# A change to a kernel

A Trainium2 kernel in raw Bass. Each change is traced through the code before it is run; then its result is given, and at the end why.

## The inputs

From the reference program:

~~~python
D_MODEL = 1024
BATCH = 1
SEQ = 512
DEPTH = 2
DEC_BATCH = 8
DEC_SEQ = 1
PAST_LEN = 2048
PAGE_SIZE = 128
N_META = 16
N_HEADS = 8
HEAD_DIM = 64
N_KV_HEADS = 4
GROUP = N_HEADS // N_KV_HEADS
ROT_DIM = HEAD_DIM // 4
ROPE_THETA = 500000.0
ATT_W = N_HEADS * HEAD_DIM
KV_W = N_KV_HEADS * HEAD_DIM
N_IDX_HEADS = 8
IDX_DIM = 64
IDX_ROT_DIM = IDX_DIM // 4
IDX_W_SCALE = (N_IDX_HEADS * IDX_DIM) ** -0.5
TOPK_MAX = 256
QBLOCK = 128
N_REC_HEADS = 4
REC_KEY_DIM = 128
REC_VAL_DIM = 128
REC_W = N_REC_HEADS * REC_KEY_DIM
REC_V = N_REC_HEADS * REC_VAL_DIM
REC_CHUNK = 64
D_FF = -(-8 * D_MODEL // (3 * 256)) * 256
EPS = 1e-6
SPLIT_SIZES = (ATT_W, KV_W, KV_W, N_IDX_HEADS * IDX_DIM, IDX_DIM, N_IDX_HEADS,
               REC_W, REC_W, REC_V, REC_V, D_MODEL, D_MODEL)
D_IN = sum(SPLIT_SIZES)
kernel_name = "meta_dsa_hgrn2_gated_hybrid_step"
_drawn_inputs = setup_inputs
def setup_inputs(seed: int = 0) -> dict:
    key = jax.random.key(seed)
    ks = jax.random.split(key, 24)
    f32 = jnp.float32
    n_pages = PAST_LEN // PAGE_SIZE
    n_pool = (DEC_BATCH * n_pages * 5) // 4
    def nrm(k, shape, scale):
        return jax.random.normal(k, shape, f32) * scale
    def gain(k, shape):
        return 1.0 + 0.01 * jax.random.normal(k, shape, f32)
    page_table = jax.random.permutation(ks[7], n_pool)[:DEC_BATCH * n_pages].reshape(DEC_BATCH, n_pages).astype(jnp.int32)
    return {
        "x_prompt": nrm(ks[0], (BATCH, SEQ, D_MODEL), 1.0),
        "x_sample": nrm(ks[1], (DEC_BATCH, DEC_SEQ, D_MODEL), 1.0),
        "cache_k": nrm(ks[2], (DEPTH, n_pool, PAGE_SIZE, N_KV_HEADS, HEAD_DIM), 1.0),
        "cache_v": nrm(ks[3], (DEPTH, n_pool, PAGE_SIZE, N_KV_HEADS, HEAD_DIM), 1.0),
        "cache_idx_k": nrm(ks[4], (DEPTH, n_pool, PAGE_SIZE, IDX_DIM), 1.0),
        "state_rec": nrm(ks[5], (DEPTH, DEC_BATCH, N_REC_HEADS, REC_KEY_DIM, REC_VAL_DIM), 0.5),
        "page_table": page_table,
        "meta_tokens": nrm(ks[6], (N_META, D_MODEL), 1.0),
        "w_in": nrm(ks[8], (DEPTH, D_MODEL, D_IN), D_MODEL ** -0.5),
        "norm_mix": gain(ks[9], (DEPTH, D_MODEL)),
        "q_norm": gain(ks[10], (DEPTH, HEAD_DIM)),
        "k_norm": gain(ks[11], (DEPTH, HEAD_DIM)),
        "lb_raw": nrm(ks[12], (DEPTH, REC_W), 0.1),
        "rec_norm": gain(ks[13], (DEPTH, REC_VAL_DIM)),
        "w_pa": nrm(ks[14], (DEPTH, ATT_W, D_MODEL), ATT_W ** -0.5),
        "w_pb": nrm(ks[15], (DEPTH, REC_V, D_MODEL), REC_V ** -0.5),
        "w_o": nrm(ks[16], (DEPTH, D_MODEL, D_MODEL), D_MODEL ** -0.5),
        "norm_ffn": gain(ks[17], (DEPTH, D_MODEL)),
        "w_gu": nrm(ks[18], (DEPTH, D_MODEL, 2 * D_FF), D_MODEL ** -0.5),
        "w_down": nrm(ks[19], (DEPTH, D_FF, D_MODEL), D_FF ** -0.5),
    }
def setup_inputs(seed=0):
    import zlib
    import numpy as np
    out = dict(_drawn_inputs(seed))
    spreads = {}
    factors = {'norm_mix': 4.014, 'q_norm': 8.0, 'k_norm': 5.218, 'rec_norm': 8.0, 'norm_ffn': 4.936}
    for name, (base, spread) in spreads.items():
        noise = np.random.default_rng([zlib.crc32(name.encode()), seed]).standard_normal(out[name].shape)
        drawn = base * np.exp(spread * noise) if base else spread * noise
        out[name] = __import__('jax').numpy.asarray(drawn.astype(out[name].dtype))
    for name, factor in factors.items():
        out[name] = (out[name] * factor).astype(out[name].dtype)
    return out
~~~

## The kernel

This version passes the check below. Parts that the changes do not touch are left out, as marked.

~~~python
def constants():
    import numpy as np
    P, T, TP = 128, 536, 528
    parts, where, at = [], {}, 0
    def add(name, a):
        nonlocal at
        full = np.zeros((P, a.shape[1]), np.float32)
        full[: a.shape[0]] = a
        where[name] = (at, a.shape[0], a.shape[1])
        parts.append(full)
        at += a.shape[1]
    i = np.arange(P)
# ... lines 13 to 49 left out
        half = 64 >> lev
# ... lines 51 to 54 left out
def build(nc, t, out):
# ... lines 56 to 60 left out
    ds = bass.ds
    P = 128
    DEPTH, DM, DFF = 2, 1024, 2816
    NP, NB = 512, 8
    META = 16
    TP = NP + META
    T = TP + NB
    HT = T // 2
    KT = DM // P
    NPOOL, PAGE, PAGES, PAST = 160, 128, 16, 2048
    TOPK_P, TOPK_S = 128, 256
# ... lines 72 to 77 left out
    SC_AT = [0, 0, 256, 640, 1152]
    COUNT = 1000
    HALVES = [64, 32, 16, 8, 4, 2, 1]
    A_TILES = [12, 8, 9, 10, 11, 4, 5, 6, 7, 0, 1, 2, 3]
    UA, UB, UC, UP, UO = 0, 16, 32, 48, 64
    HID = [12, 10]
    UG = [72, 112]
    UD = [96, 132]
    UNITS = 148
    OA, OB, OC, OP, OO = 0, 14, 30, 46, 62
    OG = [70, 102]
    OD = [94, 122]
    OUTS = 130
# ... lines 91 to 131 left out
    with ctx:
        def sb(name, shape, dt=f32):
            return ctx.enter_context(nc.sbuf_tensor(name, shape, dt))
        def sem(name):
            return ctx.enter_context(nc.semaphore(name))
        x = sb("x", [P, KT, T])
        normed = sb("normed", [P, 2, KT, T], f32r)
        raw = [sb(f"raw{i}", [P, 8, P]) for i in range(4)]
        w_hi = [sb(f"w_hi{i}", [P, 8, P], f32r) for i in range(2)]
# ... lines 141 to 149 stand in the diff
        pages_i = sb("pages_i", [P, 1], i32)
# ... lines 151 to 156 left out
        top8, top8b = top8_pair[:, 0, :], top8_pair[:, 1, :]
# ... lines 158 to 187 left out
        def place(name, shape, offset, dt=f32):
            n = 1
            for d in shape[1:]:
                n *= d
            n *= 1 if dt == u8 else 4
            assert offset + n <= size, (name, offset + n, size)
            return nc.alloc_sbuf_tensor_at(name, shape, dt, offset=base + offset)
        TB = T * 4
        A = place("proj_att", [P, 13, T], 0)
        PB0 = 29248
        B = place("proj_rec", [P, 16, T], PB0)
# ... lines 199 to 201 left out
        o = PB0 + 16 * TB
        tok = place("tok", [P, 5, 584], o); o_tok = o; o += 5 * 584 * 4
        k_dup = place("k_dup", [P, 2, T], o); o += 2 * TB
        sc = place("sc", [P, 1680], o); o_sc = o; o += 1680 * 4
# ... lines 206 to 211 stand in the diff
        code = place("code", [P, 129], o_p)
# ... lines 213 to 215 left out
        lists = place("lists", [P, 137], o_p + 4 * 544)
# ... lines 217 to 223 left out
        sq = place("sq", [P, 2, T], o_v)
        std = place("std", [P, T], o_v + 2 * TB)
        tmp = place("tmp", [P, 2, T], o_v + 3 * TB)
# ... lines 227 to 234 left out
        gate_out = place("gate_out", [P, 2, T], o_v + 3 * TB)
# ... lines 236 to 249 left out
        silu = place("silu", [P, T], 24 * TB)
# ... lines 251 to 254 left out
        acc = [ctx.enter_context(nc.psum_tensor(f"acc{i}", [P, 2, 512], f32)) for i in range(2)]
        work = [ctx.enter_context(nc.psum_tensor(f"work{i}", [P, 1024], f32)) for i in range(2)]
        def gate_in(e):
            return normed[:, 0, 2 * e:2 * e + 2, :].bitcast(f32)
        def pair(w):
            return w[:, :].rearrange("p (a b) -> p a b", a=2)[:, :, 0:HT]
        def halves(ap):
            return ap.rearrange("p (a b) -> p a b", a=2)
        def C(name, rows=None):
            at, r, c = where[name]
            return cst[0:(rows or r), at:at + c]
# ... lines 266 to 268 left out
        taken = [sem(f"taken{i}") for i in range(2)]
        filled = [sem(f"filled{i}") for i in range(2)]
        drained = [sem(f"drained{i}") for i in range(2)]
        qk_filled = [sem(f"qk_filled{i}") for i in range(2)]
# ... lines 273 to 286 stand in the diff
            eng.wait_ge(S[name], L * per + n)
        def hold(eng):
            eng.sem_inc(S["held"], 1)
        def slot_of(item):
            return ITEM[item] % 2
        def wait_filled(eng, L, item):
            eng.wait_ge(filled[ITEM[item] % 2], L * (ITEMS // 2) + ITEM[item] // 2 + 1)
            return work[ITEM[item] % 2][:, :]
        def wait_drained(eng, L, item):
            eng.wait_ge(drained[ITEM[item] % 2], L * (ITEMS // 2) + ITEM[item] // 2 + 2)
        class Order:
# ... lines 298 to 302 left out
            def settle(self):
                self.eng.wait_ge(self.s, self.L * self.per + self.n)
# ... lines 305 to 307 left out
        def wait_unit(eng, L, u):
            eng.wait_ge(unit_done, L * UNITS + u + 3)
        def take(ins, o):
            ins.then_inc(taken[o % 2], 1)
# ... lines 312 to 319 left out
        def _(sync):
# ... lines 321 to 325 left out
            sync.sem_inc(S["x_updated"], 1)
# ... lines 327 to 336 left out
            sync.dma_start(cst[:, :], csts[:, 0:t["resident"]]).then_inc(S["loads_ready"], 16)
# ... lines 338 to 343 stand in the diff
                    sync.dma_start(params[:, l, at:at + n], src.rearrange("(k p) -> p k", p=P),
                                   allow_slow_non_contiguous=True).then_inc(S["loads_ready"], 16)
                for at, src in ((16, t["q_norm"][l]), (17, t["k_norm"][l])):
                    for half in range(2):
                        sync.dma_start(params[64 * half:64 * half + 64, l, at:at + 1],
                                       src.rearrange("(p o) -> p o", o=1)).then_inc(S["loads_ready"], 16)
            with sync.Fori(0, DEPTH) as L:
                def load(u, q, slot, src, kt):
                    sync.wait_ge(hi_done, L * UNITS + u + 1)
                    sync.wait_ge(lo_done, L * UNITS + u + 1)
                    if isinstance(u, int):
                        hold(sync)
                    sync.dma_start(raw[slot][:, 0:kt, :], src).then_inc(raw_ready[slot], 16)
# ... lines 357 to 364 stand in the diff
                    load(n, n // 4, n % 4, cols(t["w_in"], tile * P), KT)
                for n in range(13, 16):
                    sync.wait_ge(lo_done, L * UNITS + n + 1)
# ... lines 368 to 457 left out
        def _(pool):
            pool.wait_ge(S["par_ready"], 1)
            with pool.Fori(0, DEPTH) as L:
                def rest(u, slot, kt):
                    s = slot % 2
                    pool.wait_ge(hi_done, L * UNITS + u + 5)
                    pool.tensor_tensor(w_lo[s][:, 0:kt, :], raw[slot][:, 0:kt, :], w_hi[s][:, 0:kt, :].bitcast(f32),
                                       ALU.subtract).then_inc(lo_done, 1)
# ... lines 466 to 521 left out
                for part in range(2):
# ... lines 523 to 525 left out
                    with pool.Fori(0, 4) as g:
                        for i in range(4):
                            rest(UD[part] + g * 4 + i, i, HID[part] // 2)
        @block.tensor
        def _(pe):
            ident = C("ident")
# ... lines 532 to 538 stand in the diff
                    pe.wait_ge(S["x_ready"], k - 1)
                for j, (r0, n) in enumerate(TILES_ALL):
                    mm = transpose(acc[k % 2][:, :, :].rearrange("p a b -> p (a b)")[:, r0:r0 + n],
                                   x_rows[0:n, j, k * P:(k + 1) * P])
                mm.then_inc(S["x_turned"], 1)
            with pe.Fori(0, DEPTH) as L:
# ... lines 545 to 549 left out
                def unit(u, s, kt, mov, k0, o, q, start=True, stop=True, fresh=None):
                    unit_part(u, s, 0, kt, kt, mov, k0, o, q, start, stop, fresh)
                def unit_part(u, s, k_at, k_end, kt, mov, k0, o, q, start=True, stop=True, fresh=None):
# ... lines 553 to 557 left out
                    for k in range(k_at, k_end):
                        if fresh is not None:
                            wait(pe, "normed_lo", L, NORMS * KT, fresh * KT + k + 1)
                        for w, part in ((w_hi, 0), (w_hi, 1), (w_lo, 0)):
                            for half in range(2):
                                mm = pe.matmul(acc[o][:, half, 0:HT], w[s][:, k, :],
                                               mov[:, part, k0 + k, half * HT:(half + 1) * HT],
                                               start=start and n == 0, stop=stop and n == 3 * kt - 1)
                            n += 1
                    if k_end == kt:
# ... lines 568 to 583 stand in the diff
                        unit(UA + g * 2 + i, i, KT, normed, 0, i, g)
                unit(12, 0, KT, normed, 0, 0, 6)
                pe.drain().then_inc(unit_done, 3)
# ... lines 587 to 899 left out
                hold(pe)
# ... lines 901 to 908 stand in the diff
                        for i in range(2):
                            unit(UG[part] + g * 2 + i, i, KT, normed, 0, i, OG[part] // 2 + g)
                    kt = HID[part] // 2
                    wait(pe, "hid_lo", L, 22, 12 if part == 0 else 22)
                    wait(pe, "hid_hi", L, 22, 12 if part == 0 else 22)
# ... lines 914 to 929 left out
        def _(act):
            for k in range(KT):
# ... lines 932 to 975 stand in the diff
                        act.wait_ge(taken[0], L * (OUTS // 2) + 8)
                        act.wait_ge(taken[1], L * (OUTS // 2) + 8)
                    if m >= 2:
                        wait_filled(act, L, ("sumsq", order[m - 2]))
                    act.activation(sq[:, m % 2, :], A[:, order[m], :], ACT.Square).then_inc(S["qk_squares"], 1)
                qk_square(0)
                qk_square(1)
                for m, n in enumerate(order):
                    if m >= 1:
                        wait(act, "qk_normed", L, 6, m)
                    drain_to(halves(std[:, :]), ("sumsq", n), ACT.Sqrt, pair(work[slot_of(("sumsq", n))]),
                             scale=1.0 / 64, bias=eps[:, 0:1])
# ... lines 988 to 1012 left out
                split(UB, 0, UB // 4)
# ... lines 1014 to 1024 stand in the diff
                        m = (j - 1) * 8 + h
# ... lines 1026 to 1028 left out
                        drain_to(relu_buf(m, n, w), ("dots", j, h), ACT.Relu, work[slot_of(("dots", j, h))][0:n, 0:w])
                        if m >= 4 and m % 4 == 0:
                            rec_unit(m // 4 - 1)
# ... lines 1032 to 1047 stand in the diff
                        n, w = TILES[j][1], WIDTH[j]
# ... lines 1049 to 1100 left out
                for c, (r0, n) in enumerate(TILES):
                    for h in range(4):
                        act.activation(X1[:, h, r0:r0 + n], B[:, 4 + h, r0:r0 + n], ACT.Exp, scale=-1.0,
                                       bias=B[:, 4 + h, r0 + n - 1:r0 + n]).then_inc(S["k_exp"], 1)
# ... lines 1105 to 1120 left out
                for h in range(4):
                    if h >= 2:
                        wait(act, "rec_f", L, 4, h - 1)
                    drain_to(halves(rec_std[h % 2]), ("rec_sumsq", h), ACT.Sqrt, pair(work[slot_of(("rec_sumsq", h))]),
                             scale=1.0 / P, bias=eps[:, 0:1])
# ... lines 1126 to 1141 left out
                with act.Fori(0, KT // 2 - 1) as g:
                    for e in range(2):
                        merged_high(g, e)
# ... lines 1145 to 1170 stand in the diff
                act.wait_ge(filled[j % 2], DEPTH * (ITEMS // 2) + j // 2 + 1)
                if j >= 2:
                    act.wait_ge(S[f"y_stored{j % 2}"], 16 * (j // 2))
                else:
                    act.wait_ge(unit_done, DEPTH * UNITS + 2)
                act.activation(y_rows[0:n, j % 2, :], work[j % 2][0:n, :], ACT.Copy).then_inc(S["y_ready"], 1)
# ... lines 1177 to 1179 left out
        def _(vec):
            TT, TS, STT = vec.tensor_tensor, vec.tensor_scalar, vec.scalar_tensor_tensor
            vec.sem_inc(S["topk"], 1)
            vec.memset(eps[:, :], EPS).then_inc(S["setup"], 1)
# ... lines 1184 to 1195 stand in the diff
                TT(lb_tmp[:, l, :], raws[:, l, :], lb_tmp[:, 4, :], ALU.subtract).then_inc(S["setup"], 1)
            vec.wait_ge(S["setup"], 6)
            vec.drain().then_inc(S["masks_ready"], 1)
            vec.wait_ge(S["bounds_exp"], 1)
            TT(lb_tmp[:, 4, :], lb_tmp[:, 2, :], lb_tmp[:, 3, :], ALU.add).then_inc(S["setup"], 1)
            vec.wait_ge(S["setup"], 7)
            vec.reciprocal(lb_tmp[:, 5, :], lb_tmp[:, 4, :]).then_inc(S["setup"], 1)
            vec.wait_ge(S["setup"], 8)
            for l in range(2):
                TT(lb_tmp[:, l, :], lb_tmp[:, 2 + l, :], lb_tmp[:, 5, :], ALU.mult).then_inc(S["setup"], 1)
            vec.wait_ge(S["setup"], 10)
            TT(params[:, 0, 19:23], lb_tmp[:, 0, :], lb_tmp[:, 0, :], ALU.subtract).then_inc(S["setup"], 1)
            TT(lb_tmp[:, 4, :], lb_tmp[:, 0, :], lb_tmp[:, 1, :], ALU.add).then_inc(S["setup"], 1)
# ... lines 1209 to 1215 stand in the diff
            vec.wait_ge(S["setup"], 15)
# ... lines 1217 to 1253 stand in the diff
                    if m >= 2:
                        wait(vec, "roped", L, 11, m - 1)
                    drain_ins(TT(halves(tmp[0:rows, m % 2, :]), pair(ps)[0:rows], halves(rope[0:rows, 1, :]), ALU.mult),
                              ("rope", n))
                vec.wait_ge(S["rope_landed"], L * 16 + 16)
                for m, n in enumerate((12, 8, 9, 10, 11)):
                    rope_tile(n, m)
                def qk_norm(m):
# ... lines 1262 to 1265 left out
                    gain = par[:, 17:18] if n >= 4 else par[:, 16:17]
# ... lines 1267 to 1276 left out
                for p0 in (0, 64):
                    dst = q_idx[p0:p0 + 64, p0:p0 + 64].rearrange("p (b i s) -> p b i s", i=4, s=2)
# ... lines 1279 to 1311 left out
                vec.tensor_reduce(new_score[:, :], new_tmp[:, :], AX.X, ALU.add).then_inc(S["index_done"], 1)
# ... lines 1313 to 1319 left out
                    vec.tensor_reduce(sc_page[:, r * 16:r * 16 + 16], buf, AX.X, ALU.add).then_inc(S["index_done"], 1)
# ... lines 1321 to 1331 left out
                def decide(m):
# ... lines 1333 to 1335 left out
                    vo.settle()
                    hold(vec)
                    vo(vec.copy_predicated(limit[:, :], enough[:, :], trial[:, :]))
# ... lines 1339 to 1344 stand in the diff
                    dst = sc[0:n, SC_AT[j]:SC_AT[j] + w]
                    for h in range(8):
# ... lines 1347 to 1351 left out
                        else:
                            wait(vec, "dots_done", L, 32, m)
                            ins = STT(dst, relu_buf(m, n, w), wh, dst, ALU.mult, ALU.add)
                        ins.then_inc(S["dots_done"], 1)
# ... lines 1356 to 1361 stand in the diff
                    vo(TT(tail, tail, C("causal")[0:n, 0:w - r0], ALU.add))
                vo.settle()
# ... lines 1364 to 1369 left out
                vo(vec.tensor_tensor_scan(rank[:, :], C("ones")[:, 0:1].broadcast_to((P, 129)), equal[:, :], 0.0,
                                          ALU.mult, ALU.add))
# ... lines 1372 to 1384 left out
                vo(STT(unpicked[:, :], above[:, P:P + 1], 0.5, C("last_page"), ALU.is_lt, ALU.mult))
                vo(TT(code[:, :], code[:, :], above[:, :], ALU.mult))
# ... lines 1387 to 1400 stand in the diff
                vo.settle()
                for half in range(2):
                    vo(TS(slot_d[:, half, :], C("iota")[:, 0:P], first_slot[:, 0:1], float(half * P), ALU.subtract, ALU.add))
# ... lines 1404 to 1408 left out
                vo.settle()
                wait_drained(vec, L, "starts")
                for half in range(2):
# ... lines 1412 to 1423 stand in the diff
                        hold(vec)
# ... lines 1425 to 1429 left out
                        hold(vec)
# ... lines 1431 to 1436 stand in the diff
                    vo(TS(d1, d1, PICKED, NEG, ALU.is_gt, ALU.mult))
# ... lines 1438 to 1487 left out
                for r in range(4):
                    ps = wait_filled(vec, L, ("sel_dots", r))
                    dst = sel_s[:, :, :].rearrange("p a (b c) -> p (a b) c", c=8)[:, 4 * r:4 * r + 4, :]
# ... lines 1491 to 1525 left out
                for s in range(2):
                    for side in range(2):
                        src = (sel_o[:, :, :, :] if side == s else pso)[64 * side:64 * side + 64, :, :, 2 * s + side]
                        vec.tensor_copy(A[64 * side:64 * side + 64, s:4:2, TP:T], src).then_inc(S["att_ready"], 1)
# ... lines 1530 to 1535 stand in the diff
                    wait(vec, "forget", L, 9, 2 * h + 1)
                    TS(K[:, h, :], B[:, 4 + h, :], -1.0, 1.0, ALU.mult, ALU.add).then_inc(S["forget"], 1)
# ... lines 1538 to 1543 left out
                        vec.tensor_tensor_scan(lf, C("ones")[:, 0:n], lf, 0.0, ALU.mult, ALU.add)\
# ... lines 1545 to 1629 left out
                with vec.Fori(0, KT // 2) as g:
                    for e in range(2):
# ... lines 1632 to 1638 left out
                        vec.wait_ge(taken[1], L * (OUTS // 2) + OP // 2 + g * 2 + e + 2)
                        TT(mix[:, 0, :], mix[:, 0, :], mix[:, 1, :], ALU.add).then_inc(S["mixed"], 1)
                        vec.wait_ge(S["merged_hi"], L * 8 + g * 2 + e + 1)
                        TT(merged[:, 1, ds(g * 2 + e, 1), :].rearrange("p a t -> p (a t)"), mix[:, 0, :],
                           merged[:, 0, ds(g * 2 + e, 1), :].rearrange("p a t -> p (a t)").bitcast(f32), ALU.subtract)\
# ... lines 1644 to 1660 stand in the diff
                        vec.wait_ge(taken[1], L * (OUTS // 2) + OG[part] // 2 + g + 2)
                        TT(hidden[:, 1, ds(g, 1), :].rearrange("p a t -> p (a t)"), act_f[:, :],
                           hidden[:, 0, ds(g, 1), :].rearrange("p a t -> p (a t)").bitcast(f32), ALU.subtract)\
# ... lines 1664 to 1681 stand in the diff
         (2, 8, 1, 256), (2, 8, 1, 256), (2, 8, 1, 64), (2, 8, 4, 128, 128)]
# ... lines 1683 to 1705 left out
~~~

## The check

Each version is built for the chip and then run in the instruction-level simulator with its race detector on. The run must end, and the outputs must be finite and agree with the reference within bounds. A version can fail by a data race, a semaphore race, a deadlock, NaN or inf, wrong values, a read of memory that it has not written, or a refusal by the build. The simulator fills memory that was never written with NaN and refuses most reads of bytes that still belong to an earlier tile.

## Change 1, to the kernel above

~~~diff
--- before.py
+++ after.py
@@ -141,9 +141,9 @@
         w_lo = [sb(f"w_lo{i}", [P, 8, P], f32r) for i in range(2)]
         cst = sb("cst", [P, t["resident"]])
         level_mask = sb("level_mask", [P, 8, P], u8)
-        params = sb("params", [P, DEPTH, 27])
+        params = sb("params", [P, DEPTH + 1, 27])
         par = sb("par", [P, 27])
-        lb_tmp = sb("lb_tmp", [P, 6, 4])
+        mix_gain = sb("mix_gain", [P, KT])
         eps = sb("eps", [P, 1])
         state = sb("state", [P, 4, P])
         last_decay = sb("last_decay", [P, 4, 5])
@@ -206,6 +206,8 @@
         ki_dup = place("ki_dup", [P, T], o); o_ss = o; o += TB
         o += 7200
         o_v = o
+        lb_tmp = place("lb_tmp", [P, 6, 4], o_tok)
+        rnorm = place("rnorm", [P, T], o_ss + TB)
         k_sel = place("k_sel", [P, 16, 256], 6 * TB)
         v_sel = place("v_sel", [P, 16, 256], o_v)
         o_p = 6 * TB
@@ -273,14 +275,14 @@
         qk_drained = [sem(f"qk_drained{i}") for i in range(2)]
         S = {n: sem(n) for n in (
             "vector_order scalar_order gpsimd_order loads_ready x_landed x_ready par_ready squares squares_used "
-            "normed_f normed_hi normed_lo qk_squares qk_normed roped dup_landed ki_dup_landed rope_landed "
+            "normed_hi normed_lo square_sum rec_acted gate_acted silu_done up_scaled qk_squares qk_normed roped dup_landed ki_dup_landed rope_landed "
             "page_rows_ready pages_gathered0 pages_gathered1 index_done dots_done topk bounds_exp x_turned "
             "weights_ready count_ready count_done list_part mask_counts slots_ready flag_ready "
             "masks_ready setup rows_ready k_gathered v_gathered row_mask exps probs att_hi att_lo q_sel_ready "
             "sel_scores sel_exp sel_probs_ready sel_out att_ready tok_stored "
             "forget scores_cleared log_forget decay_sum lev_diff lev_exp lev_ready q_decayed decay_last k_exp k_decayed state_ready state_stored "
             "v_blk_ready s0_landed0 s0_landed1 s0_ready s0_stored rec_squares rec_f rec_hi rec_lo mixed merged_hi merged_lo "
-            "x_updated act_done hid_hi hid_lo layer_begun held y_ready y_stored0 y_stored1 "
+            "x_updated act_done hid_hi hid_lo held y_ready y_stored0 y_stored1 "
             "gate_spilled0 gate_spilled1 gate_back0 gate_back1").split()}
         NORMS = 2
         def wait(eng, name, L, per, n):
@@ -338,6 +340,8 @@
             sync.dma_start(level_f[:, :, :], t["levels"]).then_inc(S["loads_ready"], 16)
             pt = t["page_table"]
             sync.dma_start(pages_i[:, :], pt.rearrange("b (g o) -> (b g) o", o=1)).then_inc(S["loads_ready"], 16)
+            sync.dma_start(params[:, DEPTH, 0:KT], t["norm_mix"][DEPTH - 1].rearrange("(k p) -> p k", p=P),
+                           allow_slow_non_contiguous=True).then_inc(S["loads_ready"], 16)
             for l in range(DEPTH):
                 for at, src, n in ((0, t["norm_mix"][l], KT), (8, t["norm_ffn"][l], KT), (18, t["rec_norm"][l], 1),
                                    (19, t["lb_raw"][l], 4)):
@@ -357,8 +361,6 @@
                 def cols(w, col, lo=0, kt=KT):
                     return w[ds(L, 1), lo * P:(lo + kt) * P, ds(col, P)].rearrange("l (k p) n -> p (l k) n", p=P)
                 first = where["cos"][0]
-                sync.wait_ge(S["layer_begun"], L + 1)
-                hold(sync)
                 sync.dma_start(rope[:, :, :], csts[:, first:first + 2 * T].rearrange("p (a t) -> p a t", a=2))\
                     .then_inc(S["rope_landed"], 16)
                 for n, tile in enumerate(A_TILES):
@@ -532,7 +534,7 @@
             def transpose(dst, src):
                 k = src.shape[0]
                 return pe.transpose(dst, src, ident[0:k, 0:k])
-            pe.wait_ge(S["loads_ready"], 304)
+            pe.wait_ge(S["loads_ready"], 320)
             pe.wait_ge(S["x_landed"], 80)
             for k in range(KT):
                 if k >= 2:
@@ -568,16 +570,13 @@
                         mm.then_inc(unit_done, 1)
                 def norm(item, w):
                     ps = begin(item)
-                    for k in range(KT):
-                        wait(pe, "squares", L, NORMS * KT, w * KT + k + 1)
-                        for half in range(2):
-                            mm = pe.matmul(pair(ps)[:, half, :], C("ones"), sq[:, k % 2, half * HT:(half + 1) * HT],
-                                           start=k == 0, stop=k == KT - 1)
-                        if k < KT - 1:
-                            mm.then_inc(S["squares_used"], 1)
+                    wait(pe, "square_sum", L, NORMS, w + 1)
+                    for half in range(2):
+                        mm = pe.matmul(pair(ps)[:, half, :], C("ones"), std[:, half * HT:(half + 1) * HT],
+                                       start=True, stop=True)
                     finish(mm, item)
+                unit(UA, 0, KT, normed, 0, 0, 0, fresh=0)
                 norm("norm1", 0)
-                unit(UA, 0, KT, normed, 0, 0, 0, fresh=0)
                 unit(UA + 1, 1, KT, normed, 0, 1, 0)
                 with pe.Fori(1, 6) as g:
                     for i in range(2):
@@ -901,8 +900,8 @@
                 with pe.Fori(0, 4) as g:
                     for i in range(2):
                         unit(UO + g * 2 + i, i, KT, merged, 0, i, OO // 2 + g)
+                unit(UG[0], 0, KT, normed, 0, 0, OG[0] // 2, fresh=1)
                 norm("norm2", 1)
-                unit(UG[0], 0, KT, normed, 0, 0, OG[0] // 2, fresh=1)
                 unit(UG[0] + 1, 1, KT, normed, 0, 1, OG[0] // 2)
                 for part in range(2):
                     with pe.Fori(1 - part, HID[part]) as g:
@@ -932,44 +931,43 @@
                 act.wait_ge(S["x_turned"], k + 1)
                 act.activation(x[:, k, :], acc[k % 2][:, :, :].rearrange("p a b -> p (a b)")[:, 0:T], ACT.Copy)\
                     .then_inc(S["x_ready"], 1)
+            def gain_hi(k, gain):
+                act.activation(normed[:, 0, k, :], x[:, k, :], ACT.Copy, scale=gain).then_inc(S["normed_hi"], 1)
+            def square(k, L, w):
+                if k >= 2:
+                    act.wait_ge(S["squares_used"], L * (2 * (KT - 1)) + w * (KT - 1) + max(1, k - 2))
+                act.activation(sq[:, k % 2, :], x[:, k, :], ACT.Square).then_inc(S["squares"], 1)
             act.wait_ge(S["setup"], 1)
-            act.wait_ge(S["loads_ready"], 304)
+            act.wait_ge(S["loads_ready"], 320)
             act.wait_ge(S["masks_ready"], 2)
             act.wait_ge(S["x_ready"], KT)
             act.activation(lb_tmp[:, 2:4, :], lb_tmp[:, 0:2, :], ACT.Exp).then_inc(S["bounds_exp"], 1)
+            for k in range(KT - 1):
+                act.wait_ge(S["x_ready"], k + 1)
+                gain_hi(k, params[:, 0, k:k + 1])
+                square(k, 0, 0)
+            act.wait_ge(S["setup"], 20)
             with act.Fori(0, DEPTH) as L:
                 so = Order(act, S["scalar_order"], L, SCA)
                 def drain_to(dst, item, func=ACT.Copy, src=None, **kw):
                     ps = wait_filled(act, L, item)
                     act.activation(dst, ps if src is None else src, func, **kw).then_inc(drained[slot_of(item)], 1)
-                def norm(item, w):
-                    if w == 0:
-                        act.wait_ge(S["x_updated"], L * 24 + 1)
-                    for k in range(KT):
-                        if w == 1:
-                            wait(act, "x_updated", L, 24, k + 2)
-                        else:
-                            act.wait_ge(S["rope_landed"], L * 16 + 16)
-                        if k >= 2:
-                            act.wait_ge(S["squares_used"], L * (2 * (KT - 1)) + w * (KT - 1) + k - 1)
-                        act.activation(sq[:, k % 2, :], x[:, k, :], ACT.Square).then_inc(S["squares"], 1)
-                    drain_to(halves(std[:, :]), item, ACT.Sqrt, pair(work[slot_of(item)]), scale=1.0 / DM, bias=eps[:, 0:1])
-                    for k in range(KT):
-                        wait(act, "normed_f", L, NORMS * KT, w * KT + k + 1)
-                        act.activation(normed[:, 0, k, :], tmp[:, k % 2, :], ACT.Copy).then_inc(S["normed_hi"], 1)
+                def root(item):
+                    drain_to(halves(rnorm[:, :]), item, ACT.Sqrt, pair(work[slot_of(item)]), scale=1.0 / DM, bias=eps[:, 0:1])
                 def split(u, slot, q, kt=KT):
                     act.wait_ge(raw_ready[slot], L * (UNITS // 4 * 16) + q * 16 + 16)
                     act.wait_ge(unit_done, L * UNITS + u + 1)
                     act.activation(w_hi[slot % 2][:, 0:kt, :], raw[slot][:, 0:kt, :], ACT.Copy).then_inc(hi_done, 1)
                 split(0, 0, 0)
+                act.wait_ge(S["x_updated"], L * 24 + 1)
+                act.wait_ge(S["x_ready"], KT)
+                gain_hi(KT - 1, mix_gain[:, KT - 1:KT])
                 split(1, 1, 0)
-                norm("norm1", 0)
-                for n, tile in enumerate(A_TILES):
-                    if n < 11:
-                        split(n + 2, (n + 2) % 4, (n + 2) // 4)
-                    wait_unit(act, L, n)
-                    take(act.activation(halves(A[:, tile, :]), acc[n % 2][:, :, 0:HT], ACT.Copy), n)
-                act.drain().then_inc(taken[1], 1)
+                square(KT - 1, L, 0)
+                split(2, 2, 0)
+                root("norm1")
+                for n in range(3, 13):
+                    split(n, n % 4, n // 4)
                 act.drain().then_inc(hi_done, 3)
                 def qk_square(m):
                     if m == 0:
@@ -1014,11 +1012,11 @@
                 split(UB + 1, 1, UB // 4)
                 def rec_unit(n):
                     split(UB + n + 2, (n + 2) % 4, (UB + n + 2) // 4)
-                    wait_unit(act, L, UB + n)
-                    if n == 0:
-                        wait(act, "index_done", L, 9, 9)
-                    take(act.activation(halves(B[:, n, :]), acc[n % 2][:, :, 0:HT],
-                                        (ACT.Silu, ACT.Sigmoid, ACT.Copy, ACT.Silu)[n // 4]), OB + n)
+                    act.wait_ge(taken[n % 2], L * (OUTS // 2) + (OB + n) // 2 + 2)
+                    hold(act)
+                    if n // 4 != 2:
+                        act.activation(B[:, n, :], B[:, n, :], (ACT.Silu, ACT.Sigmoid, None, ACT.Silu)[n // 4])\
+                            .then_inc(S["rec_acted"], 1)
                 for j in range(1, 5):
                     n = TILES[j][1]
                     for h in range(8):
@@ -1032,16 +1030,15 @@
                 for n in range(7, 16):
                     rec_unit(n)
                 def spill_gate(n):
-                    act.wait_ge(taken[n % 2], L * (OUTS // 2) + OC // 2 + n // 2 + 2)
+                    wait(act, "gate_acted", L, 16, n + 1)
                     hold(act)
                     act.dma_start(gate_dram[n // 2, :, n % 2, :], gate_out[:, n % 2, :])\
                         .then_inc(S[f"gate_spilled{n % 2}"], 16)
                 for n in range(16):
                     split(UC + n + 2, (n + 2) % 4, (UC + n + 2) // 4, KT if n < 14 else 4)
-                    wait_unit(act, L, UC + n)
-                    if n >= 2:
-                        act.wait_ge(S[f"gate_spilled{n % 2}"], L * 128 + 16 * (n // 2))
-                    take(act.activation(halves(gate_out[:, n % 2, :]), acc[n % 2][:, :, 0:HT], ACT.Sigmoid), OC + n)
+                    act.wait_ge(taken[n % 2], L * (OUTS // 2) + (OC + n) // 2 + 2)
+                    hold(act)
+                    act.activation(gate_out[:, n % 2, :], gate_out[:, n % 2, :], ACT.Sigmoid).then_inc(S["gate_acted"], 1)
                     spill_gate(n)
                 for n2 in range(4):
                     for j in range(5):
@@ -1145,26 +1142,37 @@
                 merge_next = KT
                 for e in range(2):
                     merged_high(KT // 2 - 1, e)
-                with act.Fori(0, 2) as g:
-                    for i in range(4):
-                        split(UO + g * 4 + i + 2, (i + 2) % 4, UO // 4 + g + (i + 2) // 4)
-                norm("norm2", 1)
+                for k in range(KT):
+                    if k < KT - 1:
+                        split(UO + k + 2, (k + 2) % 4, (UO + k + 2) // 4)
+                    wait(act, "x_updated", L, 24, k + 2)
+                    gain_hi(k, par[:, 8 + k:9 + k])
+                    if k == KT - 1:
+                        split(UO + k + 2, (k + 2) % 4, (UO + k + 2) // 4)
+                    square(k, L, 1)
+                root("norm2")
                 for part in range(2):
                     with act.Fori(0, HID[part] // 2) as g:
                         for e in range(2):
                             i = 2 * e
                             split(UG[part] + g * 4 + i + 2, (i + 2) % 4, UG[part] // 4 + g + (i + 2) // 4)
-                            wait_unit(act, L, UG[part] + g * 4 + i)
-                            act.activation(halves(silu[:, :]), acc[0][:, :, 0:HT], ACT.Silu).then_inc(taken[0], 1)
+                            act.wait_ge(taken[0], L * (OUTS // 2) + OG[part] // 2 + g * 2 + e + 2)
+                            act.activation(silu[:, :], silu[:, :], ACT.Silu).then_inc(S["silu_done"], 1)
                             split(UG[part] + g * 4 + i + 3, (i + 3) % 4, UG[part] // 4 + g + (i + 3) // 4)
                             act.wait_ge(S["act_done"], L * 22 + 12 * part + g * 2 + e + 1)
                             act.activation(hidden[:, 0, ds(g * 2 + e, 1), :].rearrange("p a t -> p (a t)"), act_f[:, :],
                                            ACT.Copy).then_inc(S["hid_hi"], 1)
-                    with act.Fori(0, 4 - part) as g:
-                        for i in range(4):
-                            split(UD[part] + g * 4 + i + 2, (i + 2) % 4, UD[part] // 4 + g + (i + 2) // 4)
-                split(UNITS - 2, 2, UNITS // 4 - 1)
-                split(UNITS - 1, 3, UNITS // 4 - 1)
+                    if part == 0:
+                        with act.Fori(0, 4) as g:
+                            for i in range(4):
+                                split(UD[part] + g * 4 + i + 2, (i + 2) % 4, UD[part] // 4 + g + (i + 2) // 4)
+                for k in range(KT - 1):
+                    for i in range(2):
+                        u = UD[1] + 2 * k + i + 2
+                        split(u, u % 4, u // 4)
+                    wait(act, "x_updated", L, 24, 16 + k + 2)
+                    gain_hi(k, mix_gain[:, k:k + 1])
+                    square(k, L + 1, 0)
                 so.end()
                 act.wait_ge(S["act_done"], L * 22 + 22)
             for j, (r0, n) in enumerate(TILES_ALL):
@@ -1184,12 +1192,12 @@
             vec.memset(q_idx[:, :], 0.0).then_inc(S["setup"], 1)
             vec.memset(q_sel[:, :, :, :], 0.0).then_inc(S["setup"], 1)
             vec.memset(row_base[:, :], 0.0)
-            vec.wait_ge(S["loads_ready"], 304)
+            vec.wait_ge(S["loads_ready"], 320)
             vec.tensor_copy(level_mask[:, :, :], level_f[:, :, :])
             vec.tensor_copy(pages_f[:, :], pages_i[:, :]).then_inc(S["par_ready"], 1)
             vec.wait_ge(S["par_ready"], 1)
             TS(page_base[:, :], pages_f[:, :], float(PAGE), 1.0, ALU.mult, ALU.add).then_inc(S["masks_ready"], 1)
-            raws = params[:, :, 19:23]
+            raws = params[:, 0:DEPTH, 19:23]
             TT(lb_tmp[:, 4, :], raws[:, 0, :], raws[:, 1, :], ALU.max).then_inc(S["setup"], 1)
             vec.wait_ge(S["setup"], 4)
             for l in range(2):
@@ -1209,7 +1217,7 @@
             vec.wait_ge(S["setup"], 12)
             TT(params[:, 1, 19:23], lb_tmp[:, 4, :], lb_tmp[:, 0, :], ALU.subtract).then_inc(S["setup"], 1)
             vec.wait_ge(S["setup"], 13)
-            TS(params[:, :, 23:27], params[:, :, 19:23], -1.0, 1.0, ALU.mult, ALU.add).then_inc(S["setup"], 1)
+            TS(params[:, 0:DEPTH, 23:27], params[:, 0:DEPTH, 19:23], -1.0, 1.0, ALU.mult, ALU.add).then_inc(S["setup"], 1)
             vec.wait_ge(S["setup"], 14)
             vec.wait_ge(S["par_ready"], 1)
             TS(page_rows_f[:, :], C("iota")[:, 0:4], 0.0, None, ALU.mult).then_inc(S["setup"], 1)
@@ -1217,37 +1225,51 @@
             for q in range(4):
                 TS(page_rows_f[:, q:q + 1], pages_f[:, :], 4.0, float(q), ALU.mult, ALU.add).then_inc(S["setup"], 1)
             vec.wait_ge(S["setup"], 19)
-            vec.wait_ge(S["x_ready"], KT)
+            def gain_lo(k, gain, L, w):
+                wait(vec, "normed_hi", L, NORMS * KT, w * KT + k + 1)
+                STT(normed[:, 1, k, :], x[:, k, :], gain, normed[:, 0, k, :].bitcast(f32), ALU.mult, ALU.subtract)\
+                    .then_inc(S["normed_lo"], 1)
+            def add_square(k, L, w):
+                wait(vec, "squares", L, NORMS * KT, w * KT + k + 1)
+                if k:
+                    if k >= 2:
+                        vec.wait_ge(S["squares_used"], L * (2 * (KT - 1)) + w * (KT - 1) + k - 1)
+                    TT(std[:, :], sq[:, 0, :] if k == 1 else std[:, :], sq[:, k % 2, :], ALU.add)\
+                        .then_inc(S["squares_used"], 1)
+            vec.tensor_copy(mix_gain[:, :], params[:, 0, 0:KT]).then_inc(S["setup"], 1)
+            for k in range(KT - 1):
+                gain_lo(k, params[:, 0, k:k + 1], 0, 0)
+                add_square(k, 0, 0)
             with vec.Fori(0, DEPTH) as L:
                 vo = Order(vec, S["vector_order"], L, VEC)
                 def drain_ins(ins, item):
                     ins.then_inc(drained[slot_of(item)], 1)
+                def sum_done(w):
+                    vec.wait_ge(S["squares_used"], L * (2 * (KT - 1)) + (w + 1) * (KT - 1))
+                    hold(vec)
+                    vec.drain().then_inc(S["square_sum"], 1)
+                def inverse_root(item):
+                    wait_drained(vec, L, item)
+                    vo(vec.reciprocal(rnorm[:, :], rnorm[:, :]))
+                    vo.settle()
+                def scaled(dst, n, u, o):
+                    wait_unit(vec, L, u)
+                    return TT(halves(dst), acc[n % 2][:, :, 0:HT], halves(rnorm[:, :]), ALU.mult)
+                gain_lo(KT - 1, mix_gain[:, KT - 1:KT], L, 0)
+                add_square(KT - 1, L, 0)
+                sum_done(0)
                 vo(vec.tensor_copy(par[:, :], params[:, ds(L, 1), :].rearrange("p a n -> p (a n)")))
+                vo(vec.tensor_copy(mix_gain[:, :], params[:, ds(L + 1, 1), 0:KT].rearrange("p a n -> p (a n)")))
                 for q in range(4):
                     vec.tensor_copy(page_rows[:, q:q + 1], page_rows_f[:, q:q + 1]).then_inc(S["page_rows_ready"], 1)
                 vec.wait_ge(S["page_rows_ready"], L * 8 + 4)
                 for q in range(4):
                     TS(page_rows_f[:, q:q + 1], page_rows_f[:, q:q + 1], float(NPOOL * 4), None, ALU.add)\
                         .then_inc(S["page_rows_ready"], 1)
-                vec.drain().then_inc(S["layer_begun"], 1)
-                vo.settle()
-                def norm(item, w):
-                    wait_drained(vec, L, item)
-                    vo(vec.reciprocal(std[:, :], std[:, :]))
-                    vo.settle()
-                    def rest(k):
-                        wait(vec, "normed_hi", L, NORMS * KT, w * KT + k + 1)
-                        TT(normed[:, 1, k, :], tmp[:, k % 2, :], normed[:, 0, k, :].bitcast(f32), ALU.subtract)\
-                            .then_inc(S["normed_lo"], 1)
-                    for k in range(KT):
-                        if k >= 2:
-                            wait(vec, "normed_lo", L, NORMS * KT, w * KT + k - 1)
-                        STT(tmp[:, k % 2, :], x[:, k, :], par[:, 8 * w + k:8 * w + k + 1], std[:, :], ALU.mult, ALU.mult)\
-                            .then_inc(S["normed_f"], 1)
-                        if k >= 1:
-                            rest(k - 1)
-                    rest(KT - 1)
-                norm("norm1", 0)
+                inverse_root("norm1")
+                for n, tile in enumerate(A_TILES):
+                    take(scaled(A[:, tile, :], n, n, n), n)
+                vec.drain().then_inc(taken[1], 1)
                 def rope_tile(n, m):
                     ps = wait_filled(vec, L, ("rope", n))
                     rows = 64 if n == 12 else P
@@ -1339,6 +1361,17 @@
                     if m < 31:
                         vo.settle()
                         vo(TS(trial[:, :], limit[:, :], 1 << (30 - m), None, ALU.bitwise_xor))
+                def rec_part(n):
+                    take(scaled(B[:, n, :], n, UB + n, OB + n), OB + n)
+                def gate_part(n):
+                    if n >= 2:
+                        vec.wait_ge(S[f"gate_spilled{n % 2}"], L * 128 + 16 * (n // 2))
+                        hold(vec)
+                    take(scaled(gate_out[:, n % 2, :], n, UC + n, OC + n), OC + n)
+                rest_parts = [(rec_part, n) for n in range(8, 16)] + [(gate_part, n) for n in range(16)]
+                def next_part():
+                    part, n = rest_parts.pop(0)
+                    part(n)
                 count_trial()
                 for j in range(1, 5):
                     n, w = TILES[j][1], WIDTH[j]
@@ -1356,6 +1389,8 @@
                         decide(m)
                         if m < 31:
                             count_trial()
+                        if m % 4 == 3:
+                            rec_part(m // 4)
                     wait(vec, "dots_done", L, 32, m + 1)
                     r0 = TILES[j][0]
                     tail = sc[0:n, SC_AT[j] + r0:SC_AT[j] + w]
@@ -1387,14 +1422,17 @@
                 vo.settle()
                 TS(unpicked[:, :], unpicked[:, :], NEG, None, ALU.mult).then_inc(S["flag_ready"], 1)
                 hold(vec)
-                with vec.Fori(0, 17) as r:
+                next_part()
+                for r in range(17):
                     vec.max(top8[:, :], code[:, :]).then_inc(S["list_part"], 1)
                     vec.wait_ge(S["list_part"], L * 51 + r * 3 + 1)
                     hold(vec)
-                    vec.tensor_copy(lists[:, ds(r * 8, 8)], top8[:, :]).then_inc(S["list_part"], 1)
+                    vec.tensor_copy(lists[:, r * 8:r * 8 + 8], top8[:, :]).then_inc(S["list_part"], 1)
                     vec.match_replace(code[:, :], top8[:, :], code[:, :], -1.0).then_inc(S["list_part"], 1)
                     vec.wait_ge(S["list_part"], L * 51 + r * 3 + 3)
                     hold(vec)
+                    if r % 3 == 2 or r == 16:
+                        next_part()
                 ps = wait_filled(vec, L, "starts")
                 vo(vec.tensor_copy(first_slot[:, :], ps[:, 0:1]))
                 drain_ins(vec.tensor_copy(lists[:, 136:137], ps[:, 0:1]), "starts")
@@ -1412,12 +1450,13 @@
                     TT(slot_b[:, :, half, :], slot_o[:, half:half + 1, :].broadcast_to((P, NB, P)),
                        C("page_row").unsqueeze(2).broadcast_to((P, NB, P)), ALU.mult).then_inc(S["slots_ready"], 1)
                 hold(vec)
+                next_part()
                 def score_tile(j):
                     return sc[0:TILES[j][1], SC_AT[j]:SC_AT[j] + WIDTH[j]]
                 for pair_no in range(2):
                     d0, d1 = score_tile(2 * pair_no + 1), score_tile(2 * pair_no + 2)
                     t0, t1 = top8[:, :], top8b[0:TILES[2 * pair_no + 2][1], :]
-                    with vec.Fori(0, TOPK_P // 8) as r:
+                    for r in range(TOPK_P // 8):
                         seen = L * (TOPK_P // 8 * 8) + pair_no * (TOPK_P // 8 * 4) + r * 4 + 1
                         vec.max(t0, d0).then_inc(S["topk"], 1)
                         vec.wait_ge(S["topk"], seen)
@@ -1431,6 +1470,8 @@
                         vec.match_replace(d1, t1, d1, PICKED).then_inc(S["topk"], 1)
                         vec.wait_ge(S["topk"], seen + 3)
                         hold(vec)
+                        if r % 2 == 1:
+                            next_part()
                     vec.wait_ge(S["topk"], L * (TOPK_P // 8 * 8) + (pair_no + 1) * (TOPK_P // 8 * 4) + 1)
                     hold(vec)
                     vo(TS(d0, d0, PICKED, NEG, ALU.is_gt, ALU.mult))
@@ -1530,6 +1571,8 @@
                 vec.drain().then_inc(drained[slot_of("sel_swap")], 1)
                 wait(vec, "att_ready", L, 4, 4)
                 wait_filled(vec, L, "sel_swap")
+                wait(vec, "rec_acted", L, 12, 12)
+                hold(vec)
                 for h in range(4):
                     TS(B[:, 4 + h, :], B[:, 4 + h, :], par[:, 23 + h:24 + h], par[:, 19 + h:20 + h], ALU.mult, ALU.add)\
                         .then_inc(S["forget"], 1)
@@ -1644,17 +1687,30 @@
                             .then_inc(S["merged_lo"], 1)
                         vec.wait_ge(S["merged_lo"], L * 8 + g * 2 + e + 1)
                         hold(vec)
-                with vec.Fori(0, 4) as g:
-                    for i in range(2):
-                        wait_unit(vec, L, UO + g * 2 + i)
-                        xk = x[:, ds(g * 2 + i, 1), :].rearrange("p a (b c) -> p (a b) c", b=2)
-                        TT(xk, acc[i][:, :, 0:HT], xk, ALU.add).then_inc(taken[i], 1)
-                        vec.drain().then_inc(S["x_updated"], 1)
-                norm("norm2", 1)
+                def norm_part(k, gain, L, w):
+                    gain_lo(k, gain, L, w)
+                    add_square(k, L, w)
+                def x_update(k, i):
+                    TT(halves(x[:, k, :]), acc[i][:, :, 0:HT], halves(x[:, k, :]), ALU.add).then_inc(taken[i], 1)
+                    vec.drain().then_inc(S["x_updated"], 1)
+                for k in range(KT):
+                    wait_unit(vec, L, UO + k)
+                    x_update(k, k % 2)
+                    if k:
+                        norm_part(k - 1, par[:, 8 + k - 1:8 + k], L, 1)
+                norm_part(KT - 1, par[:, 8 + KT - 1:8 + KT], L, 1)
+                sum_done(1)
+                inverse_root("norm2")
+                hold(vec)
                 for part in range(2):
                     with vec.Fori(0, HID[part]) as g:
+                        wait_unit(vec, L, UG[part] + g * 2)
+                        TT(halves(silu[:, :]), acc[0][:, :, 0:HT], halves(rnorm[:, :]), ALU.mult).then_inc(taken[0], 1)
+                        vec.wait_ge(S["silu_done"], L * 22 + 12 * part + g + 1)
+                        hold(vec)
+                        TT(silu[:, :], silu[:, :], rnorm[:, :], ALU.mult).then_inc(S["up_scaled"], 1)
+                        vec.wait_ge(S["up_scaled"], L * 22 + 12 * part + g + 1)
                         wait_unit(vec, L, UG[part] + g * 2 + 1)
-                        vec.wait_ge(taken[0], L * (OUTS // 2) + OG[part] // 2 + g + 2)
                         TT(halves(act_f[:, :]), acc[1][:, :, 0:HT], halves(silu[:, :]), ALU.mult).then_inc(taken[1], 1)
                         vec.drain().then_inc(S["act_done"], 1)
                         vec.wait_ge(S["hid_hi"], L * 22 + 12 * part + g + 1)
@@ -1664,18 +1720,24 @@
                             .then_inc(S["hid_lo"], 1)
                         vec.wait_ge(S["hid_lo"], L * 22 + 12 * part + g + 1)
                         hold(vec)
-                    with vec.Fori(0, 4) as g:
-                        for i in range(2):
-                            wait_unit(vec, L, UD[part] + g * 4 + 2 * i + 1)
-                            xk = x[:, ds(g * 2 + i, 1), :].rearrange("p a (b c) -> p (a b) c", b=2)
-                            TT(xk, acc[i][:, :, 0:HT], xk, ALU.add).then_inc(taken[i], 1)
-                            vec.drain().then_inc(S["x_updated"], 1)
+                    if part == 0:
+                        with vec.Fori(0, 4) as g:
+                            for i in range(2):
+                                wait_unit(vec, L, UD[part] + g * 4 + 2 * i + 1)
+                                xk = x[:, ds(g * 2 + i, 1), :].rearrange("p a (b c) -> p (a b) c", b=2)
+                                TT(xk, acc[i][:, :, 0:HT], xk, ALU.add).then_inc(taken[i], 1)
+                                vec.drain().then_inc(S["x_updated"], 1)
+                for k in range(KT):
+                    wait_unit(vec, L, UD[1] + 2 * k + 1)
+                    x_update(k, k % 2)
+                    if k:
+                        norm_part(k - 1, mix_gain[:, k - 1:k], L + 1, 0)
                 if ITEM.get("none") is not None:
                     wait_filled(vec, L, "none")
                     hold(vec)
                     vec.drain().then_inc(drained[1], 1)
                 vo.end()
-_STEPS = (246, 10)
+_STEPS = (247, 10)
 _INS = ["x_prompt", "x_sample", "cache_k", "cache_v", "cache_idx_k", "state_rec", "page_table", "meta_tokens", "w_in",
         "norm_mix", "q_norm", "k_norm", "lb_raw", "rec_norm", "w_pa", "w_pb", "w_o", "norm_ffn", "w_gu", "w_down"]
 _OUTS = [(1, 512, 1024), (8, 1, 1024), (2, 1, 528, 256), (2, 1, 528, 256), (2, 1, 528, 64), (2, 1, 4, 128, 128),
~~~

### Trace

1. Hunks in order.
- Buffers: `params` gains row DEPTH, `mix_gain` is new, `lb_tmp` moves to `o_tok`, `rnorm` goes to `o_ss + TB`.
- Semaphores: `normed_f` and `layer_begun` go; `square_sum rec_acted gate_acted silu_done up_scaled` come.
- sync: one more 16-count load; the `layer_begun` wait before the rope DMA goes. 304 becomes 320.
- PE: `norm` becomes two matmuls on `std`; the first unit moves ahead of `norm`.
- ACT: `gain_hi`, `square`, `root`; no more acc drains for A, B, gates; in-place Silu and Sigmoid; norm work merged into UO and UD[1].
- vec: `gain_lo`, `add_square`, `scaled`, `rec_part`, `gate_part`, `next_part`, x updates unrolled, steps 247.

2. Space and names. Resident growth is 108 + 32 - 96 = 44 bytes a partition. Semaphores rise by three. `params[:, DEPTH, 0:KT]` is loaded, and `ds(L + 1, 1)` at L=1 reads row 2, columns 0 to 7, all written. The arithmetic on `raws` and on 23:27 is cut to `0:DEPTH`, so no unwritten column is read.

3. Do the step counts agree? `vo` gains only the `mix_gain` copy; two reciprocals leave and two arrive. 246 + 1 = 247. `setup` ended at 19, the copy makes 20, and ACT waits for 20 before the loop. Vec reads `mix_gain` in `gain_lo(KT - 1, ...)` after `normed_hi` 8, which ACT raises after its `setup` wait, so that same-engine read is fenced.

4. `sq` ring, first trips. Square 0 and 1 wait for nothing; add 1 reads both and brings `squares_used` to 1. Square 2 waits max(1,0)=1, square 3 waits 1, square 4 waits 2, square 7 waits 5. Each overwritten slot's reader has finished. Add k waits k-1, so the `std` read follows the previous write. `sum_done` waits 7, drains, then raises `square_sum`; PE waits `L*2 + w + 1`. Per layer there are 14 `squares_used` and 16 `squares`; the seven made for L+1 land in the next layer's range.

5. Is `mix_gain` replaced while ACT still reads it? Vec's copy follows `add_square(KT - 1)`, which waits for a square that ACT issues after `gain_hi(KT - 1)`, and `gain_lo` has waited for that gain's completion. The new value is read at the layer's end, after `x_updated` drains.

6. Could the layer start deadlock? ACT: split 0, gain 7, split 1, square 7, split 2 (waits unit 0). PE unit 0 wants `normed_lo` 1 to 8, then `norm` wants `square_sum`, which needs square 7, issued ahead of split 2. ACT roots, vec inverts, vec takes units 0 to 12. Splits cover 0 to 12. `taken[0]` gets 7 and `taken[1]` 6 plus the drain, so with the initial 1 both are 8, as `qk_square` expects.

7. UO: ACT at k issues split 66+k (waits unit 64+k), `x_updated` k+2, gain, square. For k=7 it does split 73 after the gain. Vec's `norm_part(k - 1)` follows `x_update(k)`; square 2 needs add 1, done in vec's trip 2, which needs square 1 only. No cycle. PE unit 72 needs `normed_lo` 16, then `norm2`; vec takes acc[0] only after the inverse, and PE has already passed to `norm2`. UD[1]: u = 132+2k+i+2 runs 134 to 147, all fourteen; `x_updated` 16+k+2 matches 1+8+8+k+1.

8. Feed-forward: is silu right and ordered? gate·rnorm, Silu in place after `taken[0]` at OG/2+g+2, then times rnorm after `silu_done`, then `up_scaled`, then times the up accumulator. That is silu(gate·r)·(up·r). The counts are 22 a layer for both. Each TT has one PSUM input, which the Trainium skill's PSUM page allows for the Vector engine.

9. Parts: m%4==3 over 32 gives rec 0 to 7. `next_part` runs 1 + 6 (r=2,5,8,11,14,16) + 1 + 16 = 24 = 8 rec + 16 gates. `rec_acted` is raised for 12 of 16, and vec waits 12 before touching B[4..7]. `index_done` protected B from ACT; its printed increments sit on vec reduces, which precede vec's own writes to B. Gate slots: n=2 waits spill 16, and spill n waits `gate_acted` n+1. `rec_unit(0)` at m=4 drains its dots first, and vec raised `dots_done` for m=3 before waiting for unit UB, so that exchange advances.

10. Does the slower draining of rec and gates lock PE? Before `starts` vec takes rec 8 to 14 only, so PE must issue `starts` before unit UC+1 (which needs unit 15's acc). PE's order in lines 587 to 899 is left out. ACT issues `split(UB + n + 2)` ahead of its wait, so no printed line makes a cycle.

11. Rope without `layer_begun`: at L=0 the DMA may start before the transposes; at L=1 around unit 143. Readers still wait `rope_landed`. Whether its bytes alias `x_rows`, `level_f` or `hidden` is in left-out lines. Likewise for `rnorm`: it must survive from `root("norm1")` to the last gate, and whoever else uses the 7200 bytes after `ki_dup` is left out. `lb_tmp` over `tok` is dead after setup, and ACT passes `setup` 20 before the loop.

12. Do early writes to normed, sq and std meet live readers? In UD[1] PE reads `hidden`: `silu` at 24·TB = 51456 suggests it ends there, below o_v (above 86240). normed's last PE reader is UG[1], ordered through unit_done. In UO, PE reads `merged`, whose place is left out. At the end vec's last `norm_part(6)` may overlap the `y_rows` writes; ACT waits `unit_done` and `act_done` for that buffer, which points at the hidden region rather than o_v.

13. Precision: hi is rounded x·gain, lo the remainder, and the row factor comes after the product, so the result is equal within rounding.

14. Weighing. Every printed count, ring and order closes. What remains rests on unseen placements and on PE's order around `starts`. The riskiest new access is `rnorm` held through the top-k phase; it is written after `wait_filled` and settled by `inverse_root`, and no printed line overwrites it before the last `gate_part`. Next comes the unguarded rope DMA, whose failure would be a data race. The forecast is a pass, with moderate confidence.

Verdict before the run: it passes the check (chance of passing: 64 in 100).

### Result

The version passed the check. It also gave the right result on a Trainium2 chip.

## Why change 1 passed

A near version deadlocked:

~~~text
DeadlockException: Deadlock detected!
simulate(): machine quiescent with 22 timeline(s) still parked — deadlock:
  core 0 I-1057: parked on SemWait { wait: SyncWait { sync_type: semaphore, id: 139, ant_name: Some("page_rows_ready"), wait_mode: sem_ge_reg, wait_value: None, wait_reg: Some("Pool_tmp_1054") }, receive_overhead_ns: 8 }
  core 0 I-11992: parked on SemWait { wait: SyncWait { sync_type: semaphore, id: 105, ant_name: Some("lo_done"), wait_mode: sem_ge_reg, wait_value: None, wait_reg: Some("PE_tmp_1721") }, receive_overhead_ns: 12 }
[cut]
~~~

From that version to this one:

~~~diff
--- before.py
+++ after.py
@@ -940,11 +940,11 @@
             act.wait_ge(S["setup"], 1)
             act.wait_ge(S["loads_ready"], 320)
+            act.wait_ge(S["masks_ready"], 2)
+            act.wait_ge(S["x_ready"], KT)
+            act.activation(lb_tmp[:, 2:4, :], lb_tmp[:, 0:2, :], ACT.Exp).then_inc(S["bounds_exp"], 1)
             for k in range(KT - 1):
                 act.wait_ge(S["x_ready"], k + 1)
                 gain_hi(k, params[:, 0, k:k + 1])
                 square(k, 0, 0)
-            act.wait_ge(S["masks_ready"], 2)
-            act.wait_ge(S["x_ready"], KT)
-            act.activation(lb_tmp[:, 2:4, :], lb_tmp[:, 0:2, :], ACT.Exp).then_inc(S["bounds_exp"], 1)
             act.wait_ge(S["setup"], 20)
             with act.Fori(0, DEPTH) as L:
~~~

The easiest place to break is the start of the program, where ACT and vec now wait on each other. At k=2, `square` waits for `squares_used` to reach `max(1, k - 2)` = 1. That count comes from vec's `add_square(1, 0, 0)`, which stands after `vec.wait_ge(S["bounds_exp"], 1)`. `bounds_exp` is raised by ACT's `act.activation(lb_tmp[:, 2:4, :], lb_tmp[:, 0:2, :], ACT.Exp)`. This version issues that Exp before the `for k in range(KT - 1)` loop; its waits, `masks_ready` 2 and `x_ready` KT, need no square.

The near version issues the Exp after the loop. ACT parks in `square(2, 0, 0)`, vec parks at `bounds_exp`, and neither can move. The message does not show these two. It shows waits on `page_rows_ready`, which vec raises inside its layer loop, and on `lo_done`, which needs ACT's `split`; likely both are downstream of the pair, and the rest of the list is cut. The rule comes from the code: each engine runs its stream in order, so a wait placed ahead of the increment that its partner needs to answer it closes a cycle.

The trace in hindsight. The forecast was right. Steps 4 and 6 carried it, but neither checked the prologue for a cycle: step 4 has "square 2 waits max(1,0)=1" and does not ask whether vec can reach add 1 before `bounds_exp`; step 6 looked for a cycle only from `split(0, 0, 0)` on. The Exp's place, which decides the near version, is never named.

False: step 8, "Each TT has one PSUM input"; the TT of `silu` with `rnorm` has none, so the limit of one still holds.

Steps 10, 11 and 12 rested on left-out lines (PE's order around `starts`, what the rope bytes and the 7200 bytes alias, where `merged` lies). The passing run settles those doubts for the simulator, and the right result on the chip agrees. No second fault was named.

To carry over. When work with a two-slot ring between two engines is moved into the prologue, follow each engine's stream from its first instruction, and check for each wait that every increment the partner needs to reach the awaited one is issued before that wait.
